# A change to a kernel

A Trainium2 kernel in Tile. Each change is traced through the code before it is run; then its result is given, and at the end why.

## The inputs

From the reference program:

~~~python
D_MODEL = 1024
BATCH = 1
SEQ = 1024
DEPTH = 1
DEC_BATCH = 1
DEC_SEQ = 32
PAST_LEN = 1024
CHUNK = 64
D_MIX = D_MODEL
D_CONV = D_MIX // 2
CONV_WIDTH = 31
CONV_BUF = CONV_WIDTH - 1
D_HGRN = D_MIX - D_CONV
HGRN_HEADS = 4
HGRN_DK = D_HGRN // HGRN_HEADS
HGRN_DV = D_HGRN // HGRN_HEADS
D_IN = 2 * D_CONV + 4 * D_HGRN
SPLITS = (D_CONV, 2 * D_CONV, 2 * D_CONV + D_HGRN, 2 * D_CONV + 2 * D_HGRN, 2 * D_CONV + 3 * D_HGRN)
N_MEM = 256
MEM_HEADS = 4
MEM_HEAD_DIM = D_MODEL // MEM_HEADS
D_FF = 2816
EPS = 1e-6
kernel_name = 'hymba_conformer_hgrn2_streaming_step'
_first_inputs = setup_inputs
~~~

The reference program's inputs, by name, type and shape:

~~~text
x_prompt: float32 [1, 1024, 1024]
x_sample: float32 [1, 32, 1024]
mem_prompt: float32 [1, 256, 1024]
state_conv: float32 [1, 1, 30, 512]
state_hgrn: float32 [1, 1, 4, 128, 128]
cache_mem_k: float32 [1, 1, 256, 4, 256]
cache_mem_v: float32 [1, 1, 256, 4, 256]
ffn1_norm: float32 [1, 1024]
ffn1_w_gate: float32 [1, 1024, 2816]
ffn1_w_up: float32 [1, 1024, 2816]
ffn1_w_down: float32 [1, 2816, 1024]
mix_norm: float32 [1, 1024]
w_in: float32 [1, 1024, 3072]
conv_dw: float32 [1, 31, 512]
conv_dw_b: float32 [1, 512]
conv_ln_g: float32 [1, 512]
conv_ln_b: float32 [1, 512]
hgrn_lb: float32 [2, 512]
hgrn_norm: float32 [1, 4, 128]
w_out: float32 [1, 1024, 1024]
mem_norm: float32 [1, 1024]
mem_wk: float32 [1, 1024, 1024]
mem_wv: float32 [1, 1024, 1024]
xattn_norm: float32 [1, 1024]
xattn_wq: float32 [1, 1024, 1024]
xattn_wo: float32 [1, 1024, 1024]
ffn2_norm: float32 [1, 1024]
ffn2_w_gate: float32 [1, 1024, 2816]
ffn2_w_up: float32 [1, 1024, 2816]
ffn2_w_down: float32 [1, 2816, 1024]
final_norm: float32 [1024]
~~~

## The kernel

This version passes the check below. Parts that the changes do not touch are left out, as marked.

~~~python
from contextlib import ExitStack
import concourse.bass as bass
import concourse.tile as tile
from concourse import mybir
from concourse.masks import make_identity
from concourse._compat import with_exitstack
F32 = mybir.dt.float32
F32R = mybir.dt.float32r
I32 = mybir.dt.int32
AF = mybir.ActivationFunctionType
ALU = mybir.AluOpType
AX = mybir.AxisListType
PSUM = bass.MemoryType.PSUM
DRAM = bass.MemoryType.DRAM
P = 128
D = 1024
KT = D // P
NP = 1024
NS = 32
T = NP + NS
DFF = 2816
NF = DFF // P
TH = 528
QB = TH // 2
KH = KT // 2
RT = 88
NH = 4
# ... lines 28 to 35 left out
EPS = 1e-6
BLK = ((0, 384), (384, 384), (768, 288))
# ... lines 38 to 40 left out
LN_STEP = 4
# ... lines 42 to 50 left out
NJ = NF // 2
NM2 = KT // 2
# ... lines 53 to 55 left out
PLAIN = 3
# ... lines 57 to 61 left out
def trunk(ctx: ExitStack, tc: tile.TileContext, a: dict, o: list):
    nc = tc.nc
    act, dve, pool, pe = nc.scalar, nc.vector, nc.gpsimd, nc.tensor
    (y_p, y_s, ncv_p, nhg_p, nmk, nmv, ncv_s, nhg_s) = o
    const = ctx.enter_context(tc.tile_pool(name="const", bufs=1))
# ... lines 67 to 69 left out
    def bank(name):
        return psum["one"].tile([P, 512], F32, tag="ps", name=name)
    def two(name):
        return psum["two"].tile([P, 2, 512], F32, tag="ps2", name=name)
    ident = const.tile([P, P], F32, name="ident")
    make_identity(nc, ident)
    ones = const.tile([P, P], F32, name="ones")
    dve.memset(ones, 1.0)
    act.activation(ones[:, 0:1], ones[:, 1:2], AF.Copy)
# ... lines 79 to 81 left out
    r_t = const.tile([P, T], F32, name="r_t")
    def f32(ap):
        return ap.bitcast(F32)
    rows = [("ffn1_norm", 8), ("mix_norm", 8), ("xattn_norm", 8), ("ffn2_norm", 8), ("final_norm", 8),
            ("mem_norm", 8), ("conv_dw_b", 4), ("conv_ln_g", 4), ("conv_ln_b", 4), ("hgrn_lb", 8), ("hgrn_norm", 4)]
    nrow = sum(n for _, n in rows)
    vecs = const.tile([P, nrow], F32, name="vecs")
    dwc = const.tile([P, CW * NCT], F32, name="dwc")
    col = {nm: sum(n for _, n in rows[:i]) for i, (nm, _) in enumerate(rows)}
    lb = const.tile([P, NH], F32, name="lb")
    oml = const.tile([P, NH], F32, name="oml")
    noml = const.tile([P, NH], F32, name="noml")
    def vec_rows(t, r0, part):
        for nm, n in part:
# ... lines 96 to 102 left out
    def vec_cols(t, c0, n):
        pv = bank("pv")
        pe.transpose(pv[:, :n], t, ident[:n, :n])
        dve.tensor_copy(vecs[:, c0:c0 + n], pv[:, :n])
    def other_vectors(sp):
# ... lines 108 to 114 left out
        pd = bank("pd")
        pe.transpose(pd[:, :CW * NCT], drow, ident[:CW * NCT, :CW * NCT])
# ... lines 117 to 128 left out
        dve.tensor_tensor(lb, dd[:, 0, :], mx, ALU.mult)
        dve.tensor_scalar(noml, lb, 1.0, None, ALU.subtract)
        dve.tensor_scalar(oml, noml, -1.0, None, ALU.mult)
        yield
    def gcol(nm, i):
        c = col[nm] + i
        return vecs[:, c:c + 1]
    units = []
    def unit(src, d1):
        units.append((src, d1))
# ... lines 139 to 142 left out
    def fetch():
# ... lines 144 to 146 left out
        if isinstance(src, list):
            for o, part in src:
                n = part.shape[1]
                nc.sync.dma_start(out=t[:, o * P:(o + n) * P].rearrange("p (a b) -> p a b", a=n), in_=part)
# ... lines 151 to 168 left out
    def split():
# ... lines 170 to 177 left out
        act.activation(hi, t[:, :w], AF.Copy)
# ... lines 179 to 189 left out
    def bg(gen, rate=1.0, start=False):
        job = [gen, rate, 0.0]
        if start:
            next(gen)
        side.append(job)
        return job
    def tick():
        for job in list(side):
            job[2] += job[1]
            while job[2] >= 1.0:
                job[2] -= 1.0
                try:
                    next(job[0])
                except StopIteration:
                    side.remove(job)
                    break
    def drain(job):
        if job in side:
            for _ in job[0]:
                pass
            side.remove(job)
# ... lines 211 to 213 left out
    def chain_after(job, gen):
        while job in side:
            yield
        yield from gen
    def proj_steps(w, mcol, rhs, ks, name, by_block=False):
        hi, lo = w
        pt = [bank(f"{name}_{b}") for b in range(3)]
        outs = [pt[b][:, :BLK[b][1]] for b in range(3)]
        def steps():
            for bs in ((0,), (1,), (2,)) if by_block else ((0, 1, 2),):
                for i, (kw, kx) in enumerate(ks):
# ... lines 225 to 229 left out
    def finish(pj):
        for _ in pj[1]:
            tick()
# ... lines 233 to 238 left out
    def a_rhs(k, b):
        c0, n = BLK[b]
        return AS["A"][:, 0, k, c0:c0 + n], AS["A"][:, 1, k, c0:c0 + n]
    ALLK = [(k, k) for k in range(KT)]
    def cols(b):
        return slice(BLK[b][0], BLK[b][0] + BLK[b][1])
    def split_to(hi, lo, src, g=None):
        if g is None:
            act.activation(hi, src, AF.Copy)
            dve.tensor_tensor(lo, src, f32(hi), ALU.subtract)
        else:
            act.activation(hi, src, AF.Copy, scale=g)
            dve.scalar_tensor_tensor(lo, src, g, f32(hi), ALU.mult, ALU.subtract)
    def split_x(x, m, nm, sl=slice(0, T)):
        A = AS["A"]
        split_to(A[:, 0, m, sl], A[:, 1, m, sl], x[:, m, sl], gcol(nm, m))
    def sum_sq(npool, x, m, tag="sq", bufs=1, sl=slice(0, T), w=T, first=False):
        if m == 0 and w == T or first:
            act.activation(r_t[:, sl], x[:, m, sl], AF.Square)
        else:
            n = sl.stop - sl.start
            sq = npool.tile([P, w], F32, tag=tag, name="sq", bufs=bufs)[:, :n]
            act.activation(sq, x[:, m, sl], AF.Square)
            dve.tensor_tensor(r_t[:, sl], r_t[:, sl], sq, ALU.add)
    def rsqrt(r, v, s):
        dve.tensor_scalar(r.bitcast(I32), v.bitcast(I32), -0.5, float(0x5F3759DF), ALU.mult, ALU.add)
        for _ in range(3):
            dve.tensor_tensor(s, r, r, ALU.mult)
            dve.scalar_tensor_tensor(s, s, -0.5, v, ALU.mult, ALU.mult)
            dve.scalar_tensor_tensor(r, s, 1.5, r, ALU.add, ALU.mult)
    def col_sums(src, width, pc, c0=0):
        offs = [o for o in range(0, width - P + 1, P)] + ([width - P] if width % P else [])
# ... lines 271 to 279 stand in the diff
        out, at_ = [], c0
        for c, o in cs:
            if o + P <= at_ or o >= c0 + w:
                continue
            skip, n = at_ - o, min(o + P, c0 + w) - at_
            dg = const.tile([P, P], F32, tag="dg", name="dg", bufs=3)
            dve.tensor_scalar(dg, ident, c, None, ALU.mult)
            out.append((dg[:, skip:skip + n], at_ - c0, n))
            at_ += n
        return out
    def rows_of(dgs, w):
        pr = bank("pr")
        for dg, o, n in dgs:
            pe.matmul(pr[:, o:o + n], ones, dg, start=True, stop=True)
        return pr[:, :w]
    def spread(cs, c0, w):
        return rows_of(diags(cs, c0, w), w)
    def norm_root(wait=2):
        pc = bank("pc")
        offs = col_sums(r_t, T, pc)
        cs = list(zip(col_root(pc, len(offs), D), offs))
        for _ in range(wait):
            yield
        for c0, w in BLK:
            act.activation(r_t[:, c0:c0 + w], spread(cs, c0, w), AF.Copy)
            yield
    DORDER = ("a11", "s1", "s2", "s3", "a22", "s4", "a12")
    DSRC = {"a11": ((0, 0),), "s1": ((0, 1), (0, 0)), "s2": ((1, 1),), "s3": ((1, 1), (0, 1)), "a22": ((1, 0),),
            "s4": ((1, 1),), "a12": ((1, 0),)}
    def kp(w, c0, n):
        return w[0].rearrange("(k p) n -> p k n", p=P)[:, :, c0:c0 + n]
    def ffn_units(pre):
        up = []
        for f in range(0, NF, 2):
            for nm in ("_w_gate", "_w_up"):
                up.append(tuple(unit(kp(a[pre + nm], (f + i) * P, P), KT) for i in range(2)))
# ... lines 316 to 318 left out
        down = {}
        for nm in DORDER:
            for u in range(NU):
                ids = []
                for r, c in DSRC[nm]:
                    parts, i, end = [], u * KT, min((u + 1) * KT, NJ * NM2)
                    while i < end:
                        mp, j = divmod(i, NJ)
                        n = min(end - i, NJ - j)
                        parts.append((i - u * KT, wd[r][:, j:j + n, (c * NM2 + mp) * P:(c * NM2 + mp + 1) * P]))
                        i += n
                    ids.append(unit(parts, end - u * KT))
                down[nm, u] = ids
                fast.update(ids)
        return up, down
# ... lines 334 to 359 left out
    hd = dram.tile([len(DORDER), NJ, P, TH], F32, name="hd")
    xd = dram.tile([KT, P, T], F32, name="xd")
    def half(i):
        return slice(i * TH, (i + 1) * TH)
    def pair(ap):
        return ap.rearrange("p (u q) -> p u q", u=2)
    def own(lp, j, shape, dt, name):
        return lp.tile(shape, dt, tag=f"own{j}", name=name, bufs=1)
    class Left:
        OWN = ("a11", "a12", "a22")
        LENT = {"s2": (0, 0), "s3": (KH, 0), "s1": (0, 1), "s4": (KH, 1)}
        def __init__(self, lp):
            self.lp, self.made, self.whole = lp, {}, set()
            self.slots = [(nm, k) for nm in ("a11", "s2", "s3", "s1", "a12", "s4")
                          for k in range(2 if nm == "a12" else KH)]
        def at(self, nm, k):
            if (nm, k) not in self.made:
                if nm in self.OWN:
                    t = own(self.lp, self.OWN.index(nm) * KH + k, [P, 2, TH], F32R, nm)
                else:
                    k0, h = self.LENT[nm]
                    t = A[:, :, k0 + k, half(h)]
                self.made[nm, k] = t
            return self.made[nm, k]
        def put(self, nm, k, src):
            t = self.at(nm, k)
            act.activation(t[:, 0], src, AF.Copy)
# ... lines 387 to 390 left out
    class Blocks:
        def __init__(self, up, tp):
            self.gen, self.tp, self.made = self.make(up), tp, []
        def block(self, src):
# ... lines 395 to 398 left out
            sl = slice(n % 2 * 512, n % 2 * 512 + 512)
            hi, lo = self.hi[:, sl], self.lo[:, sl]
            act.activation(hi, src, AF.Copy)
            dve.tensor_tensor(lo, src, f32(hi), ALU.subtract)
            self.made.append((hi.rearrange("p (k n) -> p k n", k=KH), lo.rearrange("p (k n) -> p k n", k=KH)))
# ... lines 404 to 424 left out
        def ready(self, n):
            while len(self.made) < n and next(self.gen, 0) is None:
                pass
    class Hidden:
        def __init__(self, left, rp, flush):
            self.left, self.rp, self.raw, self.nl, self.ns = left, rp, {}, 0, 0
            self.flush = flush
            self.n = len(DORDER) * NJ
        def load(self, n):
            while self.nl < min(n, self.n, self.ns + HRAW):
                if self.nl % NJ == NJ - 1:
                    self.flush()
                t = self.raw[self.nl] = self.rp.tile([P, TH], F32, tag="hraw", name="hraw", bufs=HRAW)
                nc.sync.dma_start(out=t, in_=hd[self.nl // NJ, self.nl % NJ])
                self.nl += 1
        def place(self, n):
            return self.left.at(*self.left.slots[n % (2 * NJ)])
# ... lines 442 to 448 left out
    class DownBlocks:
        def __init__(self, down, lp):
            self.gen, self.lp, self.made = self.make(down), lp, []
        def make(self, down):
            keep = {}
            for nm in DORDER:
                for u in range(NU):
                    ids = down[nm, u]
# ... lines 457 to 462 left out
                    if nm == "s1":
                        keep[u] = own(self.lp, 6 + u, [P, 2 * TH], F32, "keep")[:, :n * P]
# ... lines 465 to 476 left out
                    act.activation(hi, src, AF.Copy)
                    dve.tensor_tensor(lo, src, f32(hi), ALU.subtract)
                    self.made.append((hi.rearrange("p (k n) -> p k n", k=n), lo.rearrange("p (k n) -> p k n", k=n)))
                    yield
        def ready(self, n):
            while len(self.made) < n and next(self.gen, 0) is None:
                pass
    class Up:
# ... lines 485 to 487 left out
        def tile(self, side=0):
            if side and self.late:
                return self.late.tile([P, 2, QB], F32, tag="t", name="t", bufs=12)
            return self.tp.tile([P, 2, QB], F32, tag="t", name="t", bufs=7)
# ... lines 492 to 495 left out
        def step(self, outs, p, i, hf, k):
            hi, lo = self.weight(p, i)
            for u in range(2):
                q = slice(hf * TH + u * QB, hf * TH + (u + 1) * QB)
                pe.matmul(outs[u], hi[:, k, :], A[:, 0, k, q], start=k == 0, stop=False)
                pe.matmul(outs[u], hi[:, k, :], A[:, 1, k, q], start=False, stop=False)
            for u in range(2):
                q = slice(hf * TH + u * QB, hf * TH + (u + 1) * QB)
                pe.matmul(outs[u], lo[:, k, :], A[:, 0, k, q], start=False, stop=k == KT - 1)
            tick()
        def plain(self, p, i, hf, mid=None):
            X = two("cx")
            for k in range(KT):
                if k == 3 and mid:
                    mid()
                self.step([X[:, u, :QB] for u in range(2)], p, i, hf, k)
            self.take(p, i, hf, [X[:, :, :QB]])
        def take(self, p, i, hf, outs):
            side = p % 2
            r = pair(r_t[:, half(hf)])
            t = self.g[hf, i] if side else self.tile()
            parts = [(t, r)] if len(outs) == 1 else [(t[:, u], r[:, u]) for u in range(2)]
            for o, (tu, ru) in zip(outs, parts):
                if side:
                    dve.tensor_tensor(tu, tu, ru, ALU.mult)
                dve.tensor_tensor(tu, o, tu if side else ru, ALU.mult)
# ... lines 522 to 527 left out
        def send(self, nm, j, t):
            self.pend.append((hd[DORDER.index(nm), j], t.rearrange("p u q -> p (u q)")))
# ... lines 530 to 533 left out
        def whole(self, j, key):
            g, h = self.g, self.h.setdefault(j, {})
            h[key] = g.pop(key)
            def comb(nm, x, y, op, t=None):
                h[nm] = t if t is not None else self.tile(1)
# ... lines 539 to 550 left out
        def product(self, v, nm, pt, start=True):
            blocks = self.blocks
            blocks.ready(v + 1 + AHEAD)
            hi, lo = blocks.made[v]
            blocks.made[v] = None
            for k in range(KH):
                l = self.left.at(nm, k)
                kw = {"skip_group_check": True} if not start else {}
                for u in range(2):
                    o, q = pt[:, u, :QB], slice(u * QB, (u + 1) * QB)
                    pe.matmul(o, hi[:, k, :], l[:, 0, q], start=start and k == 0, stop=False, **kw)
                    pe.matmul(o, hi[:, k, :], l[:, 1, q], start=False, stop=False, **kw)
                for u in range(2):
                    o, q = pt[:, u, :QB], slice(u * QB, (u + 1) * QB)
                    pe.matmul(o, lo[:, k, :], l[:, 0, q], start=False, stop=k == KH - 1, **kw)
                tick()
        def fast(self, left, blocks, before, more, after):
            self.left, self.blocks = left, blocks
            v, n = 0, 7 * len(self.up[PLAIN:])
            for p in range(PLAIN, len(self.up)):
                side, f = p % 2, p - p % 2
                B, t = {}, {}
                def done(key, t, pt=None):
                    src = pt if pt is not None else t
                    if side == 0:
                        self.g[key] = t = t if t is not None else self.tile()
                        act.activation(t, src, AF.Silu)
                    else:
                        dve.tensor_tensor(self.g[key], self.g[key], src, ALU.mult)
# ... lines 580 to 591 left out
                for nm in ORDER:
                    while nm not in left.whole:
                        next(before[0], None)
                    if nm == "s4":
                        if p == PLAIN:
                            drain(before)
# ... lines 598 to 604 left out
                    else:
                        pt = two(f"p{nm}")
                        B[nm] = pt[:, :, :QB]
                        self.product(v, nm, pt)
                        if nm == "a11":
                            B1 = pt
                            t["p1"] = self.tile(side)
                            act.activation(t["p1"], B[nm], AF.Copy)
# ... lines 613 to 624 left out
    def build(left, x, gain, free, blocks):
        h0, h1 = half(0), half(1)
        def norm_x(k, hf):
            xs = x[:, k, half(hf)]
            dve.scalar_tensor_tensor(xs, xs, gcol(gain, k), r_t[:, half(hf)], ALU.mult, ALU.mult)
        def puts(*todo):
            last = None
            for nm, k, src in todo:
                g = left.put(nm, k, src)
                next(g)
                if last:
                    next(last, 0)
                    yield
                last = g
            next(last, 0)
# ... lines 640 to 645 left out
        yield from puts(*[("a11", k, x[:, k, h0]) for k in range(KH)])
        while "own" not in free:
            yield
        yield from puts(*[("a12", k, x[:, KH + k, h0]) for k in range(KH)])
        while "rows" not in free:
            yield
        for k in range(KT):
            norm_x(k, 1)
            yield
        yield from puts(*[("a22", k, x[:, KH + k, h1]) for k in range(KH)])
        for k in range(KH):
            add(x[:, KH + k, h1], x[:, KH + k, h1], x[:, k, h1], ALU.add)
            yield
        for k in range(KH):
            add(x[:, k, h1], x[:, k, h0], x[:, k, h1], ALU.subtract)
            yield
            add(x[:, k, h0], x[:, KH + k, h1], x[:, k, h0], ALU.subtract)
            yield
            add(x[:, KH + k, h0], x[:, KH + k, h0], x[:, k, h0], ALU.subtract)
            yield
        todo = [("s2", 0, h0, 0), ("s3", 0, h1, 0), ("s1", KH, h1, 1), ("s4", KH, h0, 1)]
        while todo:
            job = next((j for j in todo if j[3] in free), None)
            if job is None:
                yield
                continue
# ... lines 672 to 678 stand in the diff
        def add(m, hf, p_, by=0.5):
            xs = pair(x[:, m, half(hf)])
            dve.scalar_tensor_tensor(xs, p_, by, xs, ALU.mult, ALU.add)
        def take(nm, mp, p_):
            u, m, n = U[mp], mp, mp + NM2
            if nm == "a11":
                act.activation(u, p_, AF.Copy)
                add(m, 0, p_)
            elif nm == "s1":
                add(n, 1, p_)
                add(n, 0, p_)
            elif nm == "s2":
                dve.tensor_tensor(u, u, p_, ALU.add)
                add(n, 0, u)
            elif nm == "s3":
                dve.tensor_tensor(u, u, p_, ALU.add)
                add(m, 1, u)
                add(n, 1, u)
                last(n, 1)
            elif nm == "a22":
                add(m, 1, p_, -0.5)
                last(m, 1)
            elif nm == "s4":
                add(n, 0, p_)
                last(n, 0)
            else:
                add(m, 0, p_)
# ... lines 706 to 711 stand in the diff
                for k in range(NJ):
                    i = mp * NJ + k
                    if i % KT == 0:
                        blocks.ready(pi * NU + i // KT + 3)
                        hi, lo = blocks.made[pi * NU + i // KT]
                    if pi == 0 and mp == 0:
                        hid.split(k + 1 + HLOOK)
                    hid.split((pi + 1) * NJ + (i + 1) // NM2)
                    l = hid.place(pi * NJ + k)
                    if k == 2 and nm in loads:
# ... lines 722 to 727 stand in the diff
                        pe.matmul(o, wh, l[:, 1, q], start=False, stop=False)
                    for u in range(2):
# ... lines 730 to 736 stand in the diff
    xp0 = a["x_prompt"][0]
    xsm = a["x_sample"][0]
    fps = ExitStack()
    ffn_psum(fps)
    xs0 = ExitStack()
    x0p = xs0.enter_context(tc.tile_pool(name="x0p", bufs=1, side="right", reuse_waits="tile"))
    x = x0p.tile([P, KT, T], F32, name="x0")
    lps = ExitStack()
    lp = lps.enter_context(tc.tile_pool(name="left1", bufs=1))
    left = Left(lp)
    tps = ExitStack()
    tp = tps.enter_context(tc.tile_pool(name="t1", bufs=1, reuse_waits="tile"))
    up1, down1 = plan1
    hps = ExitStack()
    hrs = ExitStack()
    H = {}
    def late_pool(xs, j, left, U):
        xs.close()
        hr = hrs.enter_context(tc.tile_pool(name=f"hraw{j}", bufs=1, side="right", reuse_waits="tile"))
        H["hid"] = Hidden(left, hr, U.flush)
        return hps.enter_context(tc.tile_pool(name=f"late{j}", bufs=1, side="right", reuse_waits="tile"))
    def down_ahead(n, down):
        if n == 3:
            H["down"] = DownBlocks(down, lp)
        if n <= 3:
            H["down"].ready((3, 2, 1, 1)[n])
        if n <= 6:
            H["hid"].split(H["hid"].ns + 2)
    def rest_plain(mid=None):
        U.weight(1, 1)
        U.weight(2, 0)
        for hf in range(2):
# ... lines 769 to 773 left out
        for hf in range(2):
            for s in range(2):
                U.plain(2, s, hf)
            blocks.ready(2)
            free.add(hf)
    with tc.manual_schedule(engines=START):
        NR = T // RT
        HR = NR // 2
        ss = const.tile([P, NR], F32, name="ss")
        rv = const.tile([P, 2, NR], F32, name="rv")
        g1 = tp.tile([rows[0][1], P], F32, name="g1")
        rowt = [own(lp, j, [P, 2 * TH], F32, "row")[:RT, :D] for j in range(NR)]
        def load_rows(hf, sl):
            for tt in range(hf * HR, hf * HR + HR):
                t = rowt[tt]
                c0 = tt * RT
                n = max(0, min(RT, NP - c0))
                nc.sync.dma_start(out=t[:n, sl], in_=xp0[c0:c0 + n, sl])
                if n < RT:
                    nc.sync.dma_start(out=t[n:, sl], in_=xsm[c0 + n - NP:c0 + RT - NP, sl])
        def first_weights():
            ws = []
            for j in range(2):
# ... lines 797 to 799 left out
                ws.append((t, hi, lo))
                U.w[0, j] = tuple(w.rearrange("p (a b) -> p a b", a=KT) for w in (hi, lo))
            state["dma"] = state["split"] = 2
            for c in range(2):
                load_rows(0, slice(c * 512, (c + 1) * 512))
# ... lines 805 to 807 left out
            for c in range(2):
                yield
                for t, hi, lo in ws:
                    sl = slice(c * 512, (c + 1) * 512)
                    act.activation(hi[:, sl], t[:, sl], AF.Copy)
                    dve.tensor_tensor(lo[:, sl], t[:, sl], f32(hi[:, sl]), ALU.subtract)
            yield
        def square(tt):
            junk = x[:RT, KT - 1, :D] if tt < HR else rowt[tt - HR]
            act.activation(junk, rowt[tt], AF.Square, accum_out=ss[:RT, tt:tt + 1])
        def roots(hf):
            sl = slice(hf * HR, hf * HR + HR)
            dve.tensor_scalar(ss[:RT, sl], ss[:RT, sl], 1.0 / D, EPS, ALU.mult, ALU.add)
            rsqrt(rv[:RT, 0, sl], ss[:RT, sl], rv[:RT, 1, sl])
        def root_rows(hf):
            for u in range(2):
                pr = bank("pr")
                for j in range(HR // 2):
                    c = hf * HR + u * HR // 2 + j
                    dg = const.tile([P, P], F32, tag="dg", name="dg", bufs=3)
                    dve.tensor_scalar(dg[:RT, :RT], ident[:RT, :RT], rv[:RT, 0, c:c + 1], None, ALU.mult)
                    pe.matmul(pr[:, j * RT:j * RT + RT], ones[:RT, :], dg[:RT, :RT], start=True, stop=True)
                act.activation(r_t[:, hf * TH + u * QB:hf * TH + (u + 1) * QB], pr[:, :QB], AF.Copy)
        def turn(hf, k):
            px = [bank("pxt") for _ in range(2)]
            for j in range(HR):
                t = rowt[hf * HR + j]
                o = j % 3 * RT
                pe.transpose(px[j // 3][:, o:o + RT], t[:, k * P:(k + 1) * P], ident[:RT, :RT])
                if hf == k == 0:
                    for _ in range(AWAKE):
                        pe.transpose(pw[:, 0, :P], ident, ident)
            g = gcol("ffn1_norm", k)
            sls = [slice(hf * TH + u * QB, hf * TH + (u + 1) * QB) for u in range(2)]
            for u in range(2):
                act.activation(A[:, 0, k, sls[u]], px[u][:, :QB], AF.Copy, scale=g)
            for u in range(2):
                dve.tensor_copy(x[:, k, sls[u]], px[u][:, :QB])
                dve.scalar_tensor_tensor(A[:, 1, k, sls[u]], px[u][:, :QB], g, f32(A[:, 0, k, sls[u]]),
                                         ALU.mult, ALU.subtract)
            nc.sync.dma_start(out=xd[k, :, half(hf)], in_=x[:, k, half(hf)])
        pw = two("warm")
        for _ in range(WARM):
            pe.transpose(pw[:, 0, :P], ident, ident)
# ... lines 852 to 855 left out
        load_rows(1, slice(0, D))
        vec_cols(g1, 0, rows[0][1])
        blocks = Blocks(up1[PLAIN:], tp)
        free = set()
        jb = build(left, x, "ffn1_norm", free, blocks)
        def gates(hf, G):
# ... lines 862 to 864 left out
            for s in range(2):
                U.take(0, s, hf, [G[s][:, :, :QB]])
# ... lines 867 to 869 left out
        for i, (hf, k) in enumerate(seq):
# ... lines 871 to 874 left out
            else:
                free.add("own")
            if k == 0:
                G0, G = G if hf else None, [two("cg")]
# ... lines 879 to 882 left out
            for s in range(2):
                if s == 1 and k == 0:
                    if hf:
                        gates(0, G0)
                        job = bg(jb)
                    G.append(two("cg"))
                U.step([G[s][:, u, :QB] for u in range(2)], 0, s, hf, k)
            for tt in ((), (0,), (1,), (2,), (3,), (4, 5), (), ())[k]:
                square(hf * HR + tt)
        rest_plain(lambda: gates(1, G))
        def more():
            t = late_pool(xs0, 1, left, U)
            bg(other_vectors(t), 0.1)
            return t
        U.fast(left, blocks, job, more, lambda n: down_ahead(n, down1))
# ... lines 898 to 902 left out
    memp = xs1.enter_context(tc.tile_pool(name="memp", bufs=1, side="right", reuse_waits="tile"))
    mT = []
    def mem_prep():
        mT.extend(own(lp, 6 + j, [P, 2, 2, NM], F32R, "mT") for j in range(4))
        for mt in range(2):
            t = own(lp, 10 + mt, [P, 2 * TH], F32, "mem")[:, :D]
            ms = memp.tile([P, 6], F32, tag="ms", name="ms", bufs=2)
# ... lines 910 to 912 left out
            for hf in range(2):
                act.activation(bank("pmq"), t[:, hf * 512:(hf + 1) * 512], AF.Square, accum_out=ms[:, hf:hf + 1])
            dve.tensor_tensor(ms[:, 2:3], ms[:, 0:1], ms[:, 1:2], ALU.add)
            dve.tensor_scalar(ms[:, 3:4], ms[:, 2:3], 1.0 / D, EPS, ALU.mult, ALU.add)
            rsqrt(ms[:, 4:5], ms[:, 3:4], ms[:, 5:6])
            dve.tensor_scalar(t, t, ms[:, 4:5], None, ALU.mult)
            yield
            yield
            for hf in range(2):
                pt = bank("pmt")
                for kk in range(4):
                    pe.transpose(pt[:, kk * P:(kk + 1) * P], t[:, (hf * 4 + kk) * P:(hf * 4 + kk + 1) * P], ident)
                for kk in range(4):
                    k = hf * 4 + kk
                    split_to(mT[k // 2][:, 0, k % 2, mt * P:(mt + 1) * P], mT[k // 2][:, 1, k % 2, mt * P:(mt + 1) * P],
                             pt[:, kk * P:(kk + 1) * P], gcol("mem_norm", k))
                yield
    sums = [0, 0]
    def last1(m, hf):
        sum_sq(memp, x, m, sl=half(hf), w=TH, first=not sums[hf])
        sums[hf] += 1
        nc.sync.dma_start(out=xd[m, :, half(hf)], in_=x[:, m, half(hf)])
        if sums == [1, KT]:
            jm.append(bg(mem_prep(), 0.2))
    jm = []
    with tc.manual_schedule(engines=START):
        down_phase(H["hid"], H["down"], x, memp, last1)
    drain(jm[0])
# ... lines 941 to 943 left out
        for _ in range(2):
# ... lines 945 to 952 left out
    psum["one"] = psx.enter_context(tc.tile_pool(name="ps", bufs=8, space=PSUM, reuse_waits="tile"))
    with tc.tile_pool(name="kvst", bufs=1, reuse_waits="tile") as kp_:
        jn = bg(normed())
        for ni, (nm, dst) in enumerate((("mem_wk", nmk), ("mem_wv", nmv))):
            for c in range(2):
                pk = [bank(f"pkv{mt}") for mt in range(2)]
                for q, ui in enumerate(u_mem[nm, c]):
                    wh, wl = w_of(ui)
# ... lines 961 to 974 left out
        drain(jn)
# ... lines 976 to 982 left out
    with tc.tile_pool(name="heads", bufs=1, reuse_waits="tile") as hp, tc.manual_schedule(engines=ORDERED):
        def tmp(tag, bufs, name=None, dt=F32):
# ... lines 985 to 1001 left out
        at = [hp.tile([P, 3, P], F32, name=f"at{i}") for i in range(3)]
# ... lines 1003 to 1031 left out
        def layer_norm():
            YB = YX // 3
            plan, cur = {}, {}
            def sums(b, sl):
# ... lines 1036 to 1040 left out
            def mean(b):
# ... lines 1042 to 1061 left out
            def scale(b, sl):
                for ct in range(NCT):
                    dve.tensor_tensor(ycv[:, ct, sl], ycv[:, ct, sl], cur["pr", b], ALU.mult)
            for b in range(3):
                sl = slice(b * YB, (b + 1) * YB)
# ... lines 1067 to 1074 left out
                end = 2 * LN_STEP + 9
# ... lines 1076 to 1080 left out
        def swish():
            for ct in range(NCT):
                act.activation(ycv[:, ct, :], ycv[:, ct, :], AF.Silu, bias=gcol("conv_ln_b", ct),
                               scale=gcol("conv_ln_g", ct))
# ... lines 1085 to 1098 left out
        for ct in range(NCT):
# ... lines 1100 to 1110 left out
            for b in range(3):
                c0, w = BLK[b]
# ... lines 1113 to 1126 left out
        drain(bg(new_conv()))
# ... lines 1128 to 1203 left out
        def stage_b(h):
# ... lines 1205 to 1249 left out
            def scale(b, pairs, cur):
# ... lines 1251 to 1258 left out
            def gate(b, cur):
                c0, w = BLK[b]
                dve.scalar_tensor_tensor(uy[:, h, c0:c0 + w], cur["py", b][:, :w], gcol("hgrn_norm", h), st["g"][b],
                                         ALU.mult, ALU.mult)
# ... lines 1263 to 1279 left out
        for h in range(NH):
# ... lines 1281 to 1286 left out
            drain(jf)
            jq = bg(evac("q", pt, st), start=True)
            pt = proj(w_of(u_head[h]["i"]), 0, a_rhs, ALLK, "phi")
            drain(jq)
            if jb is not None:
                drain(jb)
            drain(bg(evac("i", pt, st)))
            ja = bg(stage_a(h))
            if h < NH - 1:
                pt = proj(w_of(u_head[h]["g"]), 0, a_rhs, ALLK, "phg")
                drain(ja)
                drain(bg(evac("g", pt, st)))
        drain(jtaps)
# ... lines 1300 to 1302 left out
        pt = proj(w_of(u_head[NH - 1]["g"]), 0, a_rhs, ALLK, "phg")
        drain(ja)
        drain(jy)
        drain(bg(evac("g", pt, st)))
        po0 = proj_steps(w_of(u_out[0]), 0, a_rhs, ALLK, "pwo")
        for _ in range(KT - 1):
            next(po0[1])
            tick()
        drain(jb)
        drain(bg(last_out()))
# ... lines 1313 to 1318 left out
    with tc.tile_pool(name="outp", bufs=1, reuse_waits="tile") as op:
# ... lines 1320 to 1323 left out
        def sums():
# ... lines 1325 to 1329 left out
        for m in range(KT):
            ja = bg(refill()) if m == KT - 1 else None
            pt = proj(w_of(u_out[m]), 0, a_rhs, ALLK, "pwo") if m else po0[0]
            drain(ja)
# ... lines 1334 to 1340 left out
        drain(jr)
    mixo.close()
    with tc.tile_pool(name="attn", bufs=1, reuse_waits="tile") as ap:
        Q, KV, PR, OF = {}, {}, {}, {}
        def do_q(h):
            q = Q[h] = ap.tile([P, 2, 2, T], F32R, tag="q", name="q", bufs=1)
            for j in range(2):
                pt = pq0 if h == j == 0 else proj(w_of(u_q[h][j]), 0, a_rhs, ALLK, "pq")
                for b in range(3):
                    w = BLK[b][1]
                    t = ap.tile([P, 384], F32, tag="t", name="t", bufs=2)[:, :w]
                    dve.tensor_tensor(t, pt[b], r_t[:, cols(b)], ALU.mult)
# ... lines 1353 to 1364 left out
        def prep_kv(h, nm, kr, vr):
            kT = ap.tile([P, 2, 2, NM], F32R, tag="kT", name="kT", bufs=1)
            pk = bank("pkt")
            for dt_ in range(2):
                for mt in range(2):
                    pe.transpose(pk[:, dt_ * NM + mt * P:dt_ * NM + (mt + 1) * P],
                                 kr[:, mt, dt_ * P:(dt_ + 1) * P], ident)
            pk3 = pk.rearrange("p (d m) -> p d m", d=2)
            act.activation(kT[:, 0], pk3, AF.Copy)
# ... lines 1374 to 1379 left out
        def scores(h):
# ... lines 1381 to 1387 left out
            for tt in range(9):
                if tt == 8:
                    kv["s"] = prep_kv(h, "s", *raw["s"])
                    yield
                kT = kv["p" if tt < 8 else "s"][0]
                t0 = tt * P if tt < 8 else T - P
                pscore = bank("psc")[:, :NM]
# ... lines 1395 to 1401 left out
                dve.tensor_scalar(mx[:, 0:1], mx[:, 0:1], -(HD ** -0.5), None, ALU.mult)
                act.activation(pr[:, tt, :], pscore, AF.Exp, bias=mx[:, 0:1], scale=HD ** -0.5,
                               accum_out=mx[:, 1:2])
                dve.reciprocal(mx[:, 1:2], mx[:, 1:2])
                dve.tensor_scalar(pr[:, tt, :], pr[:, tt, :], mx[:, 1:2], None, ALU.mult)
                yield
        def mix_values(h):
            vT, vs, pr = KV[h]["p"][1], KV[h]["s"][1], PR[h]
            of = OF[h] = ap.tile([P, 2, 2, T], F32R, tag="q" if h == NH - 1 else "of", name="of", bufs=1)
            for b in range(3):
                c0, w = BLK[b]
                np_ = min(w, NP - c0)
                pT = ap.tile([P, 2, 2, 384], F32R, tag="pT", name="pT", bufs=1)
                for mt in range(2):
                    pt = bank("ppt")
                    for j in range(np_ // P):
                        pe.transpose(pt[:, j * P:(j + 1) * P], pr[:, c0 // P + j, mt * P:(mt + 1) * P], ident)
                    act.activation(pT[:, 0, mt, :np_], pt[:, :np_], AF.Copy)
                    dve.tensor_tensor(pT[:, 1, mt, :np_], pt[:, :np_], f32(pT[:, 0, mt, :np_]), ALU.subtract)
                if np_ < w:
                    psT = ap.tile([P, 384], F32, tag="t", name="psT", bufs=2)[:, :2 * P].rearrange("p (a b) -> p a b", b=P)
                    pt = bank("pps")
                    for mt in range(2):
                        pe.transpose(pt[:, mt * P:(mt + 1) * P], pr[:, 8, mt * P:(mt + 1) * P], ident)
                    act.activation(psT, pt.rearrange("p (a b) -> p a b", b=P)[:, 0:2, :], AF.Copy)
                yield
                for dt_ in range(2):
                    po = bank("pav")
# ... lines 1430 to 1439 left out
                    act.activation(of[:, 0, dt_, cols(b)], po[:, :w], AF.Copy)
                    dve.tensor_tensor(of[:, 1, dt_, cols(b)], po[:, :w], f32(of[:, 0, dt_, cols(b)]), ALU.subtract)
                yield
        def do_wo(h, last=None):
# ... lines 1444 to 1446 left out
            for j in range(2):
                w = w_of(u_wo[h][j])
                for jm in range(4):
# ... lines 1450 to 1453 left out
                    if last is not None:
                        last(m)
        do_q(0)
        for h in range(NH):
            js = bg(chain(scores(h), mix_values(h)), RS0 if h == 0 else RS)
# ... lines 1459 to 1462 left out
            drain(js)
        def last_wo(m):
            nc.sync.dma_start(out=xd[m], in_=x[:, m, :])
            split_x(x, m, "ffn2_norm")
            if m == KH:
                G[0] = [bank("cg")[:, :QB] for _ in range(2)]
            while m >= KH and len(ahead) < m:
                U.step(G[0], 0, 0, 0, len(ahead))
                ahead.append(m)
            if m >= BEHIND:
                sum_sq(ap, x, m - BEHIND, "pr")
# ... lines 1474 to 1480 left out
        for j in range(2):
            wh, wl = w_of(u_wo[NH - 1][j])
            for jm in range(4):
                m = j * 4 + jm
                ws = slice(jm * P, (jm + 1) * P)
                for hf in range(2):
                    pt = two("pwa")
                    for k in range(2):
                        qs = [slice(hf * TH + u * QB, hf * TH + (u + 1) * QB) for u in range(2)]
                        for u in range(2):
                            pe.matmul(pt[:, u, :QB], wh[:, k, ws], of[:, 0, k, qs[u]], start=k == 0, stop=False)
                            pe.matmul(pt[:, u, :QB], wh[:, k, ws], of[:, 1, k, qs[u]], start=False, stop=False)
                        for u in range(2):
                            pe.matmul(pt[:, u, :QB], wl[:, k, ws], of[:, 0, k, qs[u]], start=False, stop=k == 1)
                    xs = pair(x[:, m, half(hf)])
                    dve.tensor_tensor(xs, pt[:, :, :QB], xs, ALU.add)
                last_wo(m)
    lps = ExitStack()
    lp = lps.enter_context(tc.tile_pool(name="left2", bufs=1, reuse_waits="tile"))
    left = Left(lp)
    tps = ExitStack()
    tp = U.tp = tps.enter_context(tc.tile_pool(name="t2", bufs=1, reuse_waits="tile"))
    hps = ExitStack()
    hrs = ExitStack()
    with tc.manual_schedule(engines=START):
        blocks = Blocks(up2[PLAIN:], tp)
        free = {"own", "rows"}
        def norm2(pcr):
            for m in range(KT - BEHIND, KT):
                sq = [tp.tile([P, 2, QB], F32, tag="t", name="sq", bufs=7) for _ in range(2)]
                for hf in range(2):
                    act.activation(sq[hf], pair(x[:, m, half(hf)]), AF.Square)
                    rs = pair(r_t[:, half(hf)])
                    dve.tensor_tensor(rs, rs, sq[hf], ALU.add)
                yield
            yield
            pc = pcr[:, 0, QB:]
            offs = col_sums(r_t, T, pc)
            cs = list(zip(col_root(pc, len(offs), D), offs))
            for _ in range(ROOT):
                yield
            for c0 in range(0, T, QB):
                u = c0 // QB % 2
                for dg, o, n in diags(cs, c0, QB):
                    pe.matmul(pcr[:, u, o:o + n], ones, dg, start=True, stop=True)
                act.activation(r_t[:, c0:c0 + QB], pcr[:, u, :QB], AF.Copy)
                yield
        G[1], G[2] = two("cg"), two("cg")
        def opening():
            yield from norm2(two("pcr"))
            U.take(0, 0, 0, G[0])
            yield
            U.take(0, 1, 0, [G[1][:, :, :QB]])
            yield
            yield from build(left, x, "ffn2_norm", free, blocks)
        job = bg(opening())
        while len(ahead) < KT:
            U.step(G[0], 0, 0, 0, len(ahead))
            ahead.append(KT)
        for gi, (s, hf) in ((1, (1, 0)), (2, (0, 1))):
            for k in range(KT):
                U.step([G[gi][:, u, :QB] for u in range(2)], 0, s, hf, k)
        U.take(0, 0, 1, [G[2][:, :, :QB]])
        U.weight(1, 0)
        U.plain(0, 1, 1)
        rest_plain()
        U.fast(left, blocks, job, lambda: late_pool(xs2, 2, left, U), lambda n: down_ahead(n, down2))
    tps.close()
    hps.close()
    xs1 = ExitStack()
    x3p = xs1.enter_context(tc.tile_pool(name="x3p", bufs=1, side="right", reuse_waits="tile"))
    x = x3p.tile([P, KT, T], F32, name="x3")
    Y, sums = {}, [0, 0]
    def y_tile(tt):
        if tt not in Y:
# ... lines 1556 to 1571 stand in the diff
        pc = bank("pc")
        for j, tt in enumerate(tts):
            pe.matmul(pc[:, j:j + 1], r_t[:, at_tok(tt)], ones[:, 0:1], start=True, stop=True)
        return col_root(pc, len(tts), D)
    def first_tokens():
        for _ in range(2):
            yield
        tts = range(5, 9)
        cs = col_norm(tts)
        rr = x3p.tile([P, 4], F32, name="rr")
        for i in range(4):
            dve.tensor_copy(rr[:, i:i + 1], cs[i])
        yield
        for i, tt in enumerate(tts):
            y = y_tile(tt)
            for j in range(2):
                px = bank("pxf")
                for k in range(4):
                    pe.transpose(px[:, k * P:(k + 1) * P], x[:, 4 * j + k, at_tok(tt)], ident)
                act.activation(y[:, j * 512:(j + 1) * 512], px, AF.Copy, scale=rr[:, i:i + 1])
                yield
            if tt < 8:
# ... lines 1594 to 1625 stand in the diff
    fps.close()
_INS = ['x_prompt', 'x_sample', 'mem_prompt', 'state_conv', 'state_hgrn', 'cache_mem_k', 'cache_mem_v',
        'ffn1_norm', 'ffn1_w_gate', 'ffn1_w_up', 'ffn1_w_down', 'mix_norm', 'w_in', 'conv_dw', 'conv_dw_b',
        'conv_ln_g', 'conv_ln_b', 'hgrn_lb', 'hgrn_norm', 'w_out', 'mem_norm', 'mem_wk', 'mem_wv',
        'xattn_norm', 'xattn_wq', 'xattn_wo', 'ffn2_norm', 'ffn2_w_gate', 'ffn2_w_up', 'ffn2_w_down',
        'final_norm']
_OUTS = [(1, 1024, 1024), (1, 32, 1024), (1, 1, 30, 512), (1, 1, 4, 128, 128), (1, 1, 256, 4, 256),
         (1, 1, 256, 4, 256), (1, 1, 30, 512), (1, 1, 4, 128, 128)]
def kernel(**inputs):
    import numpy as _np
    import concourse.bacc as _bacc
    from concourse.bass_utils import run_bass_kernel_spmd as _run
    nc = _bacc.Bacc("TRN2", target_bir_lowering=False, num_devices=1, dynamic_dma_scratch_size=1024)
    arrays, args, outs = {}, {}, []
    for name in _INS:
        v = _np.ascontiguousarray(inputs[name])
        arrays[f"in_{name}"] = v
        args[name] = nc.dram_tensor(f"in_{name}", v.shape, mybir.dt.from_np(v.dtype), kind="ExternalInput").ap()
    for i, shape in enumerate(_OUTS):
        outs.append(nc.dram_tensor(f"out_{i}", shape, F32, kind="ExternalOutput").ap())
    with tile.TileContext(nc) as tc:
        trunk(tc, args, outs)
    r = _run(nc, [arrays], core_ids=[0])
    return tuple(r.results[0][f"out_{i}"] for i in range(len(_OUTS)))
~~~

## The check

Each version is built for the chip and then run in the instruction-level simulator with its race detector on. The run must end, and the outputs must be finite and agree with the reference within bounds. A version can fail by a data race, a semaphore race, a deadlock, NaN or inf, wrong values, a read of memory that it has not written, or a refusal by the build. The simulator fills memory that was never written with NaN and refuses most reads of bytes that still belong to an earlier tile. Tile gives a tile its slot at its first write; tiles of one tag take their slots in the order in which the code first writes them, while other ready work may be reordered; a deadlock over slots is found when the kernel is built.

## Change 1, to the kernel above

~~~diff
--- before.py
+++ after.py
@@ -271,9 +271,12 @@
         for j, o in enumerate(offs):
             pe.matmul(pc[:, c0 + j:c0 + j + 1], src[:, o:o + P], ones[:, 0:1], start=True, stop=True)
         return offs
-    def col_root(pc, m, n):
-        cv = const.tile([P, 3, 9], F32, tag="cv", name="cv", bufs=1)
-        dve.tensor_scalar(cv[:, 0, :m], pc[:, :m], 1.0 / n, EPS, ALU.mult, ALU.add)
+    def col_root(pc, m, n, part=None):
+        cv = const.tile([P, 3, 9], F32, tag="cv", name="cv", bufs=2)
+        if part is not None:
+            dve.tensor_tensor(cv[:, 0, :m], part[:, :m], pc[:, :m], ALU.add)
+        else:
+            dve.tensor_scalar(cv[:, 0, :m], pc[:, :m], 1.0 / n, EPS, ALU.mult, ALU.add)
         rsqrt(cv[:, 1, :m], cv[:, 0, :m], cv[:, 2, :m])
         return [cv[:, 1, j:j + 1] for j in range(m)]
     def diags(cs, c0, w):
@@ -672,7 +675,7 @@
             todo.remove(job)
             nm, k0, h, _ = job
             yield from puts(*[(nm, k, x[:, k0 + k, h]) for k in range(KH)])
-    def down_phase(hid, blocks, x, up_, last):
+    def down_phase(hid, blocks, x, up_, last, last_part=None):
         U = [up_.tile([P, 2, QB], F32, name=f"u{mp}") for mp in range(NM2)]
         def load_x(m, hf):
             nc.sync.dma_start(out=x[:, m, half(hf)], in_=xd[m, :, half(hf)])
@@ -706,6 +709,7 @@
                 last(m, 0)
         loads = {"a11": lambda mp: ((mp, 0), (mp + NM2, 1)), "s1": lambda mp: ((mp + NM2, 0),),
                  "s2": lambda mp: ((mp, 1),)}
+        parts = []
         for pi, nm in enumerate(DORDER):
             for mp in range(NM2):
                 pt = two("pdn")
@@ -722,6 +726,9 @@
                         for h in loads[nm](mp):
                             load_x(*h)
                     wh, wl = hi[:, i % KT, :], lo[:, i % KT, :]
+                    if last_part and pi == len(DORDER) - 1 and mp == NM2 - 1:
+                        parts.append((wh, wl, l))
+                        continue
                     for u in range(2):
                         o, q = pt[:, u, :QB], slice(u * QB, (u + 1) * QB)
                         pe.matmul(o, wh, l[:, 0, q], start=k == 0, stop=False)
@@ -730,7 +737,22 @@
                         o, q = pt[:, u, :QB], slice(u * QB, (u + 1) * QB)
                         pe.matmul(o, wl, l[:, 0, q], start=False, stop=k == NJ - 1)
                     tick()
+                if parts:
+                    break
                 take(nm, mp, pt[:, :, :QB])
+        jobs = []
+        for u in range(2 if parts else 0):
+            o, q = pt[:, u, :QB], slice(u * QB, (u + 1) * QB)
+            for k, (wh, wl, l) in enumerate(parts):
+                pe.matmul(o, wh, l[:, 0, q], start=k == 0, stop=False)
+                pe.matmul(o, wh, l[:, 1, q], start=False, stop=False)
+                pe.matmul(o, wl, l[:, 0, q], start=False, stop=k == NJ - 1)
+                tick()
+            xs = x[:, mp, q]
+            dve.scalar_tensor_tensor(xs, o, 0.5, xs, ALU.mult, ALU.add)
+            jobs.append(bg(last_part(mp, u), start=True))
+        for j in jobs:
+            drain(j)
     def ffn_psum(st):
         psum["two"] = st.enter_context(tc.tile_pool(name="ps2", bufs=3, space=PSUM, reuse_waits="tile"))
         psum["one"] = st.enter_context(tc.tile_pool(name="ps1", bufs=2, space=PSUM, reuse_waits="tile"))
@@ -1556,16 +1578,59 @@
             Y[tt] = own(lp, 6 + tt if tt < 5 else 11, [P, 2 * TH], F32, "y")[:, :D]
         return Y[tt]
     def last2(m, hf):
-        sum_sq(x3p, x, m, sl=half(hf), w=TH, first=not sums[hf])
         sums[hf] += 1
-        act.activation(x[:, m, half(hf)], x[:, m, half(hf)], AF.Copy, scale=gcol("final_norm", m))
+        xs = x[:, m, half(hf)]
+        sum_sq(x3p, x, m, sl=half(hf), w=TH, first=sums[hf] == 1)
+        act.activation(xs, xs, AF.Copy, scale=gcol("final_norm", m))
         if hf == 1 and sums[1] == KT:
             bg(first_tokens(), 0.2)
-        if hf == 0 and m % 2:
-            end = sums[0] == KT
-            job = bg(last_tokens(m - 1, end), 1.0)
-            if end:
-                drain(job)
+        if hf == 0 and m != NM2 - 1 and (m % 2 or m == NM2 - 2):
+            bg(last_tokens((m - 1, m) if m % 2 else (m,)), 1.0)
+    def last_part(m, u):
+        q = slice(u * QB, (u + 1) * QB)
+        tts = (2, 3, 4) if u else (0, 1)
+        if u == 0:
+            Y["sq"] = x3p.tile([P, 5 * P], F32, tag="sq5", name="sq5", bufs=1)
+            Y["mean"] = const.tile([P, 2, 4], F32, name="mean")
+            Y["inv"] = const.tile([P, 1], F32, name="inv")
+            dve.memset(Y["inv"], 1.0 / D)
+            dve.memset(Y["sq"][:, TH:], 0.0)
+            Y["xg"] = own(lp, 11, [P, 2 * TH], F32, "xg")
+            dve.tensor_copy(Y["xg"][:, TH:5 * P], x[:, m, TH:5 * P])
+        sq, xg = Y["sq"], Y["xg"]
+        xs = x[:, m, q]
+        pc = bank("pc")
+        for j, tt in enumerate(tts):
+            pe.matmul(pc[:, j:j + 1], r_t[:, at_tok(tt)], Y["inv"], start=True, stop=True)
+        if u:
+            dve.tensor_tensor(sq[:, q], xs, xs, ALU.mult)
+        else:
+            act.activation(sq[:, q], xs, AF.Square)
+        mean = Y["mean"][:, u]
+        dve.tensor_scalar(mean[:, :len(tts)], pc[:, :len(tts)], EPS, None, ALU.add)
+        dve.tensor_scalar(xg[:, q], xs, gcol("final_norm", m), None, ALU.mult)
+        yield
+        if not u:
+            for _ in range(5):
+                yield
+        for j, tt in enumerate(tts):
+            pe.matmul(pc[:, 4 + j:5 + j], sq[:, at_tok(tt)], Y["inv"], start=True, stop=True)
+        pt = two("pxf")
+        px = [pt[:, j // 2, j % 2 * P:j % 2 * P + P] for j in range(len(tts))]
+        for j, tt in enumerate(tts):
+            pe.transpose(px[j], xg[:, at_tok(tt)], ident)
+        cs = col_root(pc[:, 4:], len(tts), D, mean)
+        c0, c1 = m * P, (m + 1) * P
+        for j, tt in enumerate(tts):
+            y = y_tile(tt)
+            act.activation(y[:, c1:], y[:, c1:], AF.Copy, scale=cs[j])
+            if u:
+                dve.tensor_scalar(y[:, :c0], y[:, :c0], cs[j], None, ALU.mult)
+                dve.tensor_scalar(y[:, c0:c1], px[j], cs[j], None, ALU.mult)
+            else:
+                act.activation(y[:, :c0], y[:, :c0], AF.Copy, scale=cs[j])
+                act.activation(y[:, c0:c1], px[j], AF.Copy, scale=cs[j])
+            nc.sync.dma_start(out=y_p[0, tt * P:(tt + 1) * P, :], in_=y)
     def at_tok(tt):
         return slice(tt * P, (tt + 1) * P) if tt < 8 else slice(T - P, T)
     def col_norm(tts):
@@ -1594,32 +1659,20 @@
                 nc.sync.dma_start(out=y_p[0, tt * P:(tt + 1) * P, :], in_=y)
             else:
                 nc.sync.dma_start(out=y_s[0], in_=y[P - NS:, :])
-    def last_tokens(m0, end):
-        if not end:
-            for _ in range(5):
-                yield
-        pt = two("pxf")
-        ps = bank("pxs")
-        px = {}
-        ms = slice(m0 * P, (m0 + 2) * P)
+    def last_tokens(ms):
+        for _ in range(5):
+            yield
+        pt, ps = two("pxf"), bank("pxs")
+        c0, c1 = ms[0] * P, (ms[-1] + 1) * P
+        px = [pt[:, tt // 2, tt % 2 * 256:tt % 2 * 256 + c1 - c0] for tt in range(4)] + [ps[:, :c1 - c0]]
         for tt in range(5):
-            px[tt] = pt[:, tt // 2, tt % 2 * 256:tt % 2 * 256 + 256] if tt < 4 else ps[:, :256]
-            for i in range(2):
-                pe.transpose(px[tt][:, i * P:(i + 1) * P], x[:, m0 + i, at_tok(tt)], ident)
-        if end:
-            cs = col_norm(range(5))
+            for j, m in enumerate(ms):
+                pe.transpose(px[tt][:, j * P:(j + 1) * P], x[:, m, at_tok(tt)], ident)
         for tt in range(5):
-            y = y_tile(tt)
-            if not end:
-                act.activation(y[:, ms], px[tt], AF.Copy)
-                continue
-            act.activation(y[:, ms.stop:], y[:, ms.stop:], AF.Copy, scale=cs[tt])
-            dve.tensor_scalar(y[:, :ms.start], y[:, :ms.start], cs[tt], None, ALU.mult)
-            dve.tensor_scalar(y[:, ms], px[tt], cs[tt], None, ALU.mult)
-            nc.sync.dma_start(out=y_p[0, tt * P:(tt + 1) * P, :], in_=y)
+            act.activation(y_tile(tt)[:, c0:c1], px[tt], AF.Copy)
         yield
     with tc.manual_schedule(engines=START):
-        down_phase(H["hid"], H["down"], x, x3p, last2)
+        down_phase(H["hid"], H["down"], x, x3p, last2, last_part)
     xs1.close()
     hrs.close()
     lps.close()
~~~

### Trace

**1. Hunks, in order.**
- `col_root`: new `part` argument; tag `cv` in `const` goes from 1 to 2 bufs; with `part` it adds SBUF and PSUM columns.
- `down_phase` signature: gains `last_part=None`.
- `parts` list: the last product (`a12`, `mp == 3`) is collected, not issued.
- Tail: two column halves `u`, each with 33 matmuls, one DVE add, and a `last_part` job.
- `last2`: increments before `sum_sq`; starts `last_tokens` with tuples of chunks.
- `last_part`: tiles `sq5` (x3p), `mean` and `inv` (const), `xg` (tag `own11`); PSUM tags `ps` and `ps2`.
- `last_tokens`: loses the `end` branch, takes a tuple.
- Final call passes `last_part`.

**2. Which product is deferred?** `DORDER` has 7 entries and `NM2` is 4, so the condition holds for `pi == 6`, `mp == 3`. For k = 0..10, `i` = 33..43. Each trip appends `(wh, wl, l)` and continues, so no matmul and no `tick()` happens. After the loop `if parts: break` leaves `mp` at 3 and skips `take`. Phase 1 passes no `last_part`, so `parts` stays empty and `range(0)` runs nothing.

**3. Do the collected operands survive?** NJ is 11 and `parts` cuts 44 blocks by KT = 8, so a pass has 6 units and 42 blocks in all. `blocks.ready(pi * NU + i // KT + 3)` asks for 42 at `i` = 24, still in `mp` 2. No block remains to be made while `parts` is filled. `hi, lo` come from block 4 for `i` up to 39 (fetched at `i` = 32) and from block 5 at 40. Hidden rows: `place(66 + k)` maps to slots 0..10, and 77 is the total, so no later row replaces them. The lines of `DownBlocks` that choose the `hi`/`lo` tag are left out; with no later block, nothing printed rewrites them.

**4. Arithmetic of the tail.** For each u, k = 0 starts on `wh, l[:,0]`, and k = 10 stops on `wl`: the same three products as before. `xs = x[:, mp, q]` is chunk 3, columns 0..263 then 264..527. The old route was `add(m, 0, p_)`, scale 0.5, half 0. These agree. The halves of `pt` are separate 2 KiB banks, so one `first_mm` cannot clear the other group's bits; the Trainium skill limits the clear to one bank.

**5. Which chunks reach `last_tokens`?** `s4` calls `last(n, 0)` for n = 4..7: m = 5 gives (4,5) and m = 7 gives (6,7). `a12` gives m = 0 nothing, m = 1 gives (0,1), m = 2 equals `NM2 - 2` and gives (2,). Chunk 3 is left for `last_part`. So every `y` column except 384..511 is written. For (2,), the job needs five yields, and its ticks come only in the tail: tick 6 of u = 0 runs the transposes and copies, tick 7 retires it. `last_part(3, 0)` begins after tick 11, so its scaling of `y` comes later in program order.

**6. Could `xg` collide with `first_tokens` on `own11`?** Tokens 5..8 use `own11`, one buffer. If `xg` were first written before `Y[8]`, a slot cycle could follow. `first_tokens` is started when `sums[1] == KT`, in the last `take` of `a22`. It yields 2 + 1 + 8 times, so ends on call 12, which at 0.2 is tick 60. Five additions of 0.2 make exactly 1.0. `s4` has 44 ticks and `a12` before deferral has 33, 77 together. The generator ends with 17 ticks spare. `xg` then only waits for `Y[8]`'s store, whose instruction is already traced.

**7. Sum of squares.** `sums[hf] += 1` then `first=sums[hf] == 1` equals the old test. `r_t` half 0 holds chunks 4..7 and 0..2, seven of eight. Half 1 holds all eight. `sq` holds chunk 3 squared for 0..527 and zero for 528..639 through `dve.memset(Y["sq"][:, TH:], 0.0)`. Token block 4 covers 512..639, so its 16 columns from half 0 get the eighth term and the rest get zero. `inv` is 1/D; `mean` is the sum of the chunks held in `r_t`, over D, plus EPS; `col_root` with `part` adds the rest and skips a second division. The value under the root is right.

**8. Unwritten reads?** u = 0 reads `sq` and `xg` over 0..255; written 0..263. u = 1 reads 256..639: 256..263 from u = 0, 264..527 now, 528..639 from the memset and from `dve.tensor_copy(Y["xg"][:, TH:5 * P], x[:, m, TH:5 * P])`. That source was already multiplied by `final_norm` in `last2(3, 1)`, while `xg[:, q]` multiplies the raw half. The mixture is uniform. In `y`, `c1:` is 512..1023 and `:c0` is 0..383, both written in step 5; 384..511 is written fresh.

**9. PSUM slots and queue order.** Tag `ps` has 2 buffers. u = 0's `pc` is held over the first six ticks of u = 1: one resume from the first yield, five inner yields, then the rest on tick 6. The `ps` of (2,) was read before. u = 1's `pc` is made after tick 11. No third bank is live. Tag `ps2` has 3: `pt`, the old `pxf` of (2,), and u = 0's `pxf`; u = 1's needs a slot whose readers are already traced on ACT. On PE, tick 6 waits for ACT's square and DVE's `xg`, both depending on u = 0 matmuls issued earlier, and `xg` also on `Y[8]`'s store, whose instruction is already traced. No cycle.

**10. Bank conflicts and group flags in `pc`.** Columns 0.. and 4.. share a bank. Each matmul starts and stops alone, and `first_mm` clears bits, not data, so column 0 survives. PE writing column 4 while DVE reads column 0 would be a collision, but Tile serializes same-bank pairs within a tile. Likewise ACT or DVE against PE in `pxf`.

**11. Operand rules.** `tensor_tensor(cv, part, pc)` has one PSUM input, as the skill's VectorE rule allows. Scale operands are [P,1] fp32. The shape of `px[j]` is 128 columns, inside one bank: j = 2 goes to bank 1. `mean[:, :m]` has m up to 3 of 4.

**12. Lifetimes and space.** `cs` slices of u = 0 stay in one `cv` buffer; the second serves u = 1. `drain(j)` finishes u = 1, and the u = 0 job is already out of `side`. Growth is 2560 B in `x3p`, and 108 B, 32 B and 4 B before padding in `const`; the totals cannot be formed from the printed lines.

**13. Weighing.** No fault was found. The riskiest new access is `xg` on `own11`; the count of 60 ticks against 77 closes it, with `y_tile` making `Y[8]` earlier. The residual doubt is space and the unseen `hi`/`lo` tags. The forecast is that this version should pass.

Verdict before the run: it passes the check (chance of passing: 83 in 100).

### Result

The version passed the check. It also gave the right result on a Trainium2 chip.

## Why change 1 passed

A near version was refused by the build:

~~~text
AssertionError: scalar_tensor_tensor: in0 and in1 cannot both be in PSUM; an instruction reads at most one non-scalar input from PSUM (copy one to SBUF first)
  line 750, in down_phase: tick()
  line 202, in tick: next(job[0])
  line 1619, in last_part: cs = col_root(pc, len(tts), D, 4)
  line 277, in col_root: dve.scalar_tensor_tensor(cv[:, 0, :m], pc[:, :m], EPS, pc[:, at_:at_ + m], ALU.add, ALU.add)
~~~

From that version to this one:

~~~diff
--- before.py
+++ after.py
@@ -272,8 +272,8 @@
             pe.matmul(pc[:, c0 + j:c0 + j + 1], src[:, o:o + P], ones[:, 0:1], start=True, stop=True)
         return offs
-    def col_root(pc, m, n, at_=0):
-        cv = const.tile([P, 3, 9], F32, tag="cv", name="cv", bufs=1)
-        if at_:
-            dve.scalar_tensor_tensor(cv[:, 0, :m], pc[:, :m], EPS, pc[:, at_:at_ + m], ALU.add, ALU.add)
+    def col_root(pc, m, n, part=None):
+        cv = const.tile([P, 3, 9], F32, tag="cv", name="cv", bufs=2)
+        if part is not None:
+            dve.tensor_tensor(cv[:, 0, :m], part[:, :m], pc[:, :m], ALU.add)
         else:
             dve.tensor_scalar(cv[:, 0, :m], pc[:, :m], 1.0 / n, EPS, ALU.mult, ALU.add)
@@ -1592,4 +1592,5 @@
         if u == 0:
             Y["sq"] = x3p.tile([P, 5 * P], F32, tag="sq5", name="sq5", bufs=1)
+            Y["mean"] = const.tile([P, 2, 4], F32, name="mean")
             Y["inv"] = const.tile([P, 1], F32, name="inv")
             dve.memset(Y["inv"], 1.0 / D)
@@ -1606,4 +1607,6 @@
         else:
             act.activation(sq[:, q], xs, AF.Square)
+        mean = Y["mean"][:, u]
+        dve.tensor_scalar(mean[:, :len(tts)], pc[:, :len(tts)], EPS, None, ALU.add)
         dve.tensor_scalar(xg[:, q], xs, gcol("final_norm", m), None, ALU.mult)
         yield
@@ -1617,5 +1620,5 @@
         for j, tt in enumerate(tts):
             pe.transpose(px[j], xg[:, at_tok(tt)], ident)
-        cs = col_root(pc, len(tts), D, 4)
+        cs = col_root(pc[:, 4:], len(tts), D, mean)
         c0, c1 = m * P, (m + 1) * P
         for j, tt in enumerate(tts):
~~~

The easiest place to break is the root of a sum split over two column groups of one PSUM tile: the sum from `r_t` in `pc[:, :m]` (seven chunks for half-0 tokens, all eight for half-1 tokens) and chunk 3's sum in `pc[:, 4:]`. Adding them in one VectorE instruction would take two tensor inputs from PSUM. This version first copies one group out with `dve.tensor_scalar(mean[:, :len(tts)], pc[:, :len(tts)], EPS, None, ALU.add)` into the SBUF tile `Y["mean"]`. Then `dve.tensor_tensor(cv[:, 0, :m], part[:, :m], pc[:, :m], ALU.add)` has a single PSUM input.

The deciding rule is in the build message: at most one non-scalar input from PSUM. The Trainium skill's PSUM page gives the same limit and says the chip reads the second input as zeros without an error. The near version passed `pc[:, :m]` and `pc[:, at_:at_ + m]` together and was refused in `col_root`. No program resulted, so zeros on a chip from that code are not run.

The sums stay correct because `inv` holds 1/D, EPS is added once, and `sq` is zero beyond `TH`, so token block 4 gains a term only in its 16 half-0 columns.

The trace in hindsight. The forecast was right. Step 11 decided it: it counted one PSUM input in the new add, the very point on which the near version was refused. Recounted: 42 blocks, 33 matmuls per half, the job ending on tick 60 of 77, the `u = 0` job running its remaining part on tick 6 of `u = 1`, and 2560, 108, 32 and 4 bytes all hold. Step 3 rested partly on the left-out `hi`/`lo` lines, and step 12 left the space total open; the pass settles both doubts for this version. The chip result separately supports the values.

To carry over. When a change combines two results held in PSUM in one VectorE instruction, count its PSUM tensor inputs, and check that one result is first moved to SBUF with scale and epsilon applied once.
